# Transformer layer: attention and pooling branches, gating, layer norm, gated FFN

A Trainium2 kernel in Tile, and a series of changes to it. Each change is traced through the code, then its result is given.

Operands are split into a high and a low F32R part, and `mm3` forms each product with three matmuls into a PSUM bank of the eight-slot pool `ps`. Many weight blocks go through `seven`, a seven-product scheme that keeps running sums in `chain` and `low` and leaves its last Y product and its consumer in `pending` until the next `flush()`. Most weights stream through `fetch` into a ring of `RING = 5` slots, and `weights` runs up to `LEAD = 3` chunks ahead. After `w_out`, rows are normalised in `xs`, turned by `ln1_T` into `hT_hi` and `hT_lo`, passed through the gated FFN into `fT`, and multiplied by `w_fo` in seven products built on `fo_mm`. Tracked reads and writes order the engines, while `keep_in_program_order` and `issue_after` hold chosen instructions to the code's order.

## The inputs

The reference program's inputs, by name, type and shape:

~~~text
x: float32 [1, 512, 1024]
w_in: float32 [1, 1024, 4096]
rel_bias: float32 [8, 32]
w_pool_group: float32 [1, 4, 128, 128]
pool_scale: float32 [1, 512]
w_branch_attn: float32 [1, 512, 1024]
w_branch_pool: float32 [1, 512, 1024]
w_out: float32 [1, 1024, 1024]
ln1_g: float32 [1, 1024]
ln1_b: float32 [1, 1024]
w_ffn_in: float32 [1, 1024, 5632]
conv_w: float32 [1, 3, 2816]
conv_b: float32 [1, 2816]
w_ffn_out: float32 [1, 2816, 1024]
ln2_g: float32 [1, 1024]
ln2_b: float32 [1, 1024]
~~~

## The kernel

This version passes the check below. Parts that the changes do not touch are left out, as marked.

~~~python
import math
from contextlib import ExitStack
from functools import partial
import concourse.bass as bass
import concourse.tile as tile
from concourse import mybir
from concourse._compat import with_exitstack
F32 = mybir.dt.float32
F32R = mybir.dt.float32r
AF = mybir.ActivationFunctionType
ALU = mybir.AluOpType
PSUM = bass.MemoryType.PSUM
P = 128
S = 512
D = 1024
KT = D // P
NT = S // P
H = 8
DH = 64
DFF = 2816
NF = DFF // P
POOL_WINDOWS = (2, 4, 8, 16)
N_BUCKETS = 32
MAX_DISTANCE = 128
ALPHA = 2.0 ** 0.25
EPS = 1e-5
NEG = -1e30
STRIP = 640
PAD = 16
LEAD = 3
RING = 5
SLOT = D + 64
BESIDE = 2
TMP = 7
PLAIN = (3, 2)
WARM = (512,) * 7 + (128,) * 8
RAW = 1
KH = NF // 2
TAIL = 8
GSEVEN = 1
BRANCH = (("z", 0), ("z", 1), ("z", 2), ("br", 6), ("o", 0), ("o", 1), ("o", 2), ("br", 7))
SEVEN = tuple(range(1, NF))
BOTH = 4
HELD = 3
MX = 1
TURNS = (6, 6, 5)
COVER = 2
BEGUN = 3
AHEAD = {"A": 4, "X": 5, "D": 6}
EARLY = {("i", 1, "X"): 3, ("i", 1, "D"): 2, ("i", 2, "A"): 3, ("i", 2, "X"): 2, ("i", 2, "D"): 3, ("f", 3, "A"): 2}
SUMMED = (("i", 1),)
T3_DURING = (2, 0)
PRODUCTS = ("B11", "B21", "T1", "T2", "B22", "T3", "T4")
class InLine:
    def __init__(self, tc, engine):
        self.tc, self.engine, self.on = tc, engine, False
    def __getattr__(self, name):
        call = getattr(self.engine, name)
        def issue(*a, **kw):
            ins = call(*a, **kw)
            return self.tc.keep_in_program_order(ins) if self.on else ins
        return issue
@with_exitstack
def layer_kernel(ctx: ExitStack, tc: tile.TileContext, xT, x, w_v, w_c, rel_bias, invcnt, w_group,
                 pscale, w_br, w_out, lnr, w_fi, convp, w_fo, out):
    nc = tc.nc
    VEC, ACT, TEN = (InLine(tc, e) for e in (nc.vector, nc.scalar, nc.tensor))
    const = ctx.enter_context(tc.tile_pool(name="const", bufs=1))
    wp = ctx.enter_context(tc.tile_pool(name="wp", bufs=1))
    edge = ctx.enter_context(tc.tile_pool(name="edge", bufs=1, side="right"))
    edge.tile([P, 8], F32, name="edge_t")
    actp = ExitStack()
    act = actp.enter_context(tc.tile_pool(name="act", bufs=1, side="right"))
    ps = ctx.enter_context(tc.tile_pool(name="ps", bufs=8, space=PSUM))
    dram = ctx.enter_context(tc.tile_pool(name="dram", bufs=1, space=bass.MemoryType.DRAM))
    def bank(name):
        return ps.tile([P, S], F32, tag="ps", name=name)
    def flip(v):
        (pst, pn), (_, n) = v.ap
        return bass.AP(tensor=v.tensor, offset=v.offset + P - 1, ap=[[pst, pn], [P, n // P], [-1, P]])
    def split(hi, lo, src, copy=None):
        if copy:
            copy(hi, src)
        else:
            state["hi"] = ACT.activation(hi, src, AF.Copy)
        for then in state.pop("mid", ()):
            then()
        state["lo"] = VEC.tensor_tensor(lo, src, hi.bitcast(F32), op=ALU.subtract)
        return state["lo"]
# ... lines 90 to 94 left out
    def add(key, *tiles):
        at[key] = len(chunks)
        chunks.extend(tiles)
    def add_seven(key, *two, which="AXDY"):
        pair_of[key] = two
        for q in which:
            add((*key, q), (key, q))
# ... lines 102 to 132 left out
    def slot(i, n, near=False):
        o = BESIDE if near else 0
        return tuple(wp.tile([P, SLOT], F32R, tag=f"w{q}", name=f"w{q}{i}", bufs=RING)[:, o:o + n]
                     for q in ("hi", "lo"))
    state = {"next": 0, "limit": WO0 - 1}
    added = {}
    def fetch(pool=None, early=None):
        i = state["next"]
        state["next"] = i + 1
        for q, ahead in AHEAD.items():
            while coming[q]:
                key = coming[q][0]
                n, f = key
                lead_ = EARLY.get((n, f, q), ahead)
                if not homes.get((n, q)) or at[n, f, q] > i + (lead_ if q != "A" or (n, f - 1) in pair_of else 0):
                    break
                with ExitStack() as held:
                    if (n, f, q) == ("i", 1, "X"):
                        held.enter_context(tc.issue_after(state["neg"].ins))
                    if (n, f, q) in (("i", 1, "D"), ("i", 2, "A"), ("i", 2, "X"), ("i", 2, "D")):
                        held.enter_context(tc.issue_after(state["plain"].ins))
                    if (n, f, q) == ("i", 2, "X"):
                        held.enter_context(tc.issue_after(state["sum"].ins))
                    if (n, f, q) in (("f", COVER // 2 + 3, "X"), ("f", COVER // 2 + 3, "D")):
                        held.enter_context(tc.issue_after(state["A5"].ins))
                    fetch_raw(coming[q].pop(0), q)
        if isinstance(chunks[i], tuple):
            ready[i] = (fetch_fo if i >= FO0 else fetch_seven)(i, *chunks[i])
            return
        raw = wp.tile([P, D], F32, tag="wraw", name=f"wraw{i}", bufs=3)
        if pool is None:
            hi, lo = slot(i, D, i in plain)
        else:
            hi = pool.tile([P, D], F32R, name=f"whi{i}")
            lo = pool.tile([P, D], F32R, name=f"wlo{i}")
        parts = 2 if early else 1
        for c in range(parts):
            sl = slice(c * (D // parts), (c + 1) * (D // parts))
            (nc.scalar if early else nc.sync).dma_start(raw[:, sl], chunks[i][:, sl])
            split(hi[:, sl], lo[:, sl], raw[:, sl])
            if c == 0 and early:
                state["w0"] = raw[:, sl]
                early()
        ready[i] = (hi, lo)
# ... lines 177 to 179 left out
    def araw(f):
        return wp.tile([P, D], F32, tag="wraw", name=f"araw{f}", bufs=3)
# ... lines 182 to 202 left out
    def form_y(key, c):
        raw = raws[key, "A"]
        o = raw[:, :S] if c else raws[key, "X"][:, S:]
        VEC.tensor_tensor(raw[:, c * S:(c + 1) * S], o, raw[:, c * S:(c + 1) * S], op=ALU.add)
        half_sums[key] = c + 1
# ... lines 208 to 227 left out
    def half(name, sl):
        return w_fo[int(name[1]) - 1, 2 - int(name[2])][:, sl]
    def piece(c):
        return slice(c * D, min((c + 1) * D, KH * S))
    def fetch_fo(i, name, c):
# ... lines 233 to 237 left out
        else:
            raw = wp.tile([P, D], F32, tag="wraw", name=f"wraw{i}", bufs=3)[:, :n]
# ... lines 240 to 247 left out
    def weights(i):
        while state["next"] <= min(i + LEAD, state["limit"]):
            fetch()
        return ready[i]
    def mm3(out_, w, a, start, stop, pin=False, **kw):
        (wh, wl), (ah, al) = w, a
        ins = TEN.matmul(out_, wh, ah, start=start, stop=False, **kw)
        if pin:
            tc.keep_in_program_order(ins)
        TEN.matmul(out_, wh, al, start=False, stop=False, **kw)
        state["mm"] = TEN.matmul(out_, wl, ah, start=False, stop=stop, **kw)
    def split3(v, a):
        return tuple(t.rearrange("p (a c) -> p a c", a=a) for t in v)
    t1, t2 = slice(0, 256), slice(256, 512)
    k1, k2 = slice(0, 4), slice(4, 8)
    parts = ("nT1", "T3", "nT2", "T4")
    def flush():
        if pending:
            pending.pop()()
    def t_form(n, tt, b11, b12, b21, b22, cut=True, c=slice(0, 256)):
        if n in ("nT1", "T3"):
            v, a = {"nT1": (b11, b11), "T3": (b12, b22)}[n]
            VEC.tensor_tensor(v, a, b12, op=ALU.subtract)
        else:
            v, a = {"nT2": (b22, b11), "T4": (b21, b22)}[n]
            VEC.scalar_tensor_tensor(v, a, -1.0, v, op0=ALU.mult, op1=ALU.subtract)
        if cut:
            split(*(t[:, :, c] for t in tt[n]), v)
        return v
    def s_mm(key, q, part, act_, b, start, pin=False):
        wh, wl = split3(weights(at[(*key, q)]), 4 if q == "D" else KT)
        for k in range(4):
            mm3(b, (wh[:, 4 * part + k, :], wl[:, 4 * part + k, :]), (act_[0][:, k, :], act_[1][:, k, :]),
                start and k == 0, k == 3, pin and k == 0, skip_group_check=not start)
    def seven_a(key, whole, y):
        one = key[0] == "f"
        ba = bank(f"sa{key[0]}{key[1]}")
        bc = ba if one else bank(f"sc{key[0]}{key[1]}")
        s_mm(key, "A", 0, (whole[0][:, k1, t1], whole[1][:, k1, t1]), ba[:, 256:], True)
        if not one:
            ACT.activation(y, ba[:, 256:], AF.Copy)
        s_mm(key, "A", 1, (whole[0][:, k2, t1], whole[1][:, k2, t1]), bc[:, :256], not one)
        if one:
            ACT.activation(y, ba[:, 256:], AF.Copy)
        return ba, bc
    def seven(key, whole, tt, y, u, done, between=None, begun=None, turned=False):
        ba, bc = begun or seven_a(key, whole, y)
        bb = bank(f"sb{key[0]}{key[1]}")
        chain, low, c11 = ba[:, 256:], bb[:, :256], bc[:, :256]
        def b_(k, t):
            return whole[0][:, k, t], whole[1][:, k, t]
        flush()
        s_mm(key, "X", 0, tt["T3"], low, True)
        state["low"] = nc.scalar.activation(u[:, t2], low, AF.Copy, scale=-1.0 if turned else 1.0)
        s_mm(key, "Y", 0, tt["nT2"], chain, False)
        state["Y0"] = state["mm"]
        nc.scalar.activation(u[:, t1], chain, AF.Copy)
        s_mm(key, "D", 0, tt["T4"], low, False)
        nc.vector.tensor_tensor(u[:, t1], u[:, t1], low, op=ALU.add)
        if between:
            between()
        s_mm(key, "X", 1, tt["nT1"], chain, False, between or key == ("f", NF - 1))
        nc.vector.tensor_tensor(u[:, t2], u[:, t2], chain, op=ALU.subtract if turned else ALU.add)
        state["add"] = added[key] = nc.vector.tensor_tensor(ba[:, t1], y, c11, op=ALU.add)
        def close():
            s_mm(key, "Y", 1, b_(k2, t2), chain, False, between or key == ("f", NF - 1))
            done(ba, u)
        pending.append(close)
    xT_hi = act.tile([P, KT, S], F32R, tag="actT_hi", name="xT_hi")
    xT_lo = act.tile([P, KT, S], F32R, tag="actT_lo", name="xT_lo")
    keepp = ExitStack()
    keepz = keepp.enter_context(tc.tile_pool(name="keepz", bufs=1, reuse_waits="tile"))
    zT = keepz.tile([P, 4, S], F32, tag="zT", name="zT")
    quad = ExitStack()
    gq = quad.enter_context(tc.tile_pool(name="gq", bufs=1, side="right", reuse_waits="tile"))
    qraw = [gq.tile([P, D], F32, name=f"quad{n}") for n in range(4)]
    quads = [t.rearrange("p (k t) -> p k t", k=4) for t in qraw]
    gX, gD = gq.tile([P, D], F32, name="gX"), gq.tile([P, S], F32, name="gD")
    attn = ExitStack()
    av = attn.enter_context(tc.tile_pool(name="av", bufs=3, side="right", reuse_waits="tile"))
    strips = {}
    pooling = ExitStack()
    pb = pooling.enter_context(tc.tile_pool(name="pb", bufs=1, side="right", reuse_waits="tile"))
    wg = pb.tile([P, 4, P], F32, name="wg")
    phase = ExitStack()
    pw = phase.enter_context(tc.tile_pool(name="pw", bufs=1, reuse_waits="tile"))
    ti = {n: tuple(pw.tile([P, 4, 256], F32R, name=f"i{n}_{q}") for q in ("hi", "lo")) for n in parts}
    xr = [pw.tile([P, 4, S], F32, name=f"xr{n}") for n in range(2)]
    small = const.tile([P, 24], F32, name="small")
    eps_t, dummy = small[:, 0:1], small[:, 1:2]
    mv = small[:, 2:2 + 2 * NT].rearrange("p (a b) -> p a b", b=2)
    rstd = small[:, 2 + 2 * NT:2 + 4 * NT].rearrange("p (a b) -> p a b", b=2)
    nc.gpsimd.memset(eps_t, EPS)
    nc.scalar.activation(dummy, eps_t, AF.Copy)
    wb_ = bank("warm_ps")
    for w in WARM:
        nc.tensor.matmul(wb_[:, :w], *(nc.const_aps.tensor(1.0, [P, n], mybir.dt.bfloat16) for n in (P, w)),
                         start=True, stop=True)
    def load_x(kt, xk, c=slice(0, S), copy=None):
        state["x"] = nc.sync.dma_start(xk[:, c], xT[kt * P:(kt + 1) * P, c])
        state["xlo"] = split(xT_hi[:, kt, c], xT_lo[:, kt, c], xk[:, c], copy)
    for kt in range(KT):
        xk = xr[kt // 4][:, kt % 4, :]
        if kt == 0:
            load_x(kt, xk, slice(0, 256), nc.vector.tensor_copy)
            fetch(early=lambda: load_x(kt, xk, slice(256, 512), nc.vector.tensor_copy))
        else:
            load_x(kt, xk)
# ... lines 356 to 359 left out
    rel = pb.tile([H, N_BUCKETS], F32, name="rel")
    nc.sync.dma_start(rel, rel_bias)
    cinv = pb.tile([P, PAD], F32, name="cinv")
    nc.sync.dma_start(cinv, bass.AP(tensor=invcnt.tensor, offset=invcnt.offset, ap=[[0, P], [1, PAD]]))
    psc = pb.tile([P, 4], F32, name="psc")
    nc.sync.dma_start(psc, pscale)
    cvp = const.tile([P, NF, 4], F32, name="cvp")
    nc.sync.dma_start(cvp, convp)
    ident = const.tile([P, P], F32, name="ident")
# ... lines 369 to 373 left out
    F_d = dram.tile([H, STRIP], F32, name="F_d")
    def load_strip(h):
        strips[h] = av.tile([P, S], F32, tag="strip", name=f"strip{h}", bufs=4)
        nc.gpsimd.dma_start(strips[h], bass.AP(tensor=F_d.tensor, offset=F_d.offset + h * STRIP,
                                               ap=[[1, P], [1, S]]))
    def make_table():
        F_sb = av.tile([P, S], F32, tag="strip", name="F_sb", bufs=4)
# ... lines 381 to 394 left out
    def write_table(F_sb):
        nc.gpsimd.dma_start(F_d[:, :S], F_sb[:H, :])
    def write_end():
        neg = av.tile([P, S], F32, tag="strip", name="neg", bufs=4)
        nc.vector.memset(neg[:H, :STRIP - S], NEG)
        state["neg"] = nc.sync.dma_start(F_d[:, S:], neg[:H, :STRIP - S])
    state["limit"] = 3
    vv = av.tile([P, NT, H * DH], F32, name="vv", bufs=1)
# ... lines 403 to 424 left out
    QK = {}
    def split_heads(p, *behind):
        qh, ql, kh, kl = QK[p] = [av.tile([P, S], F32R, tag=t, name=f"{t}_{p}", bufs=1)
# ... lines 428 to 435 left out
    def pool_sum(j, b, sign=1.0, eng=None):
        eng = eng or nc.gpsimd
        w = POOL_WINDOWS[j]
        pt = pb.tile([P, PAD + S], F32, tag="tmp", name=f"pt{j}", bufs=TMP)
# ... lines 440 to 442 left out
        while sh < w:
            nxt = pb.tile([P, PAD + S], F32, tag="tmp", name=f"pw{j}_{sh}", bufs=TMP)
# ... lines 445 to 460 left out
    def pool_out(j):
        b = bank(f"zb{j}")
        nc.tensor.matmul(b, wg[:, j, :], dif[j], start=True, stop=True)
        nc.scalar.activation(zT[:, j, :], b, AF.Copy, scale=psc[:, j:j + 1])
# ... lines 465 to 501 left out
    def heads_done(p, ba):
        raw_q[p] = qraw[p][:, :S]
        state["copy"] = nc.scalar.activation(raw_q[p], ba, AF.Copy)
# ... lines 505 to 536 left out
    def maxima(h, dst, behind):
        pp = aw.tile([P, 10 * P], F32, tag="pp", name=f"pp{h}")
        nm = aw.tile([P, NT], F32, tag="nm", name=f"nm{h}")
        rs = aw.tile([P, NT], F32, tag="rs", name=f"rs{h}")
# ... lines 541 to 550 left out
    def softmax(h):
        pp, nm, rs = Ps[h]
        for i in range(NT):
            n = (i + 1) * P
            exps[h] = nc.scalar.activation(pp[:, offs[i]:offs[i] + n], pp[:, offs[i]:offs[i] + n], AF.Exp,
                                           bias=nm[:, i:i + 1], accum_out=rs[:, i:i + 1])
# ... lines 557 to 566 left out
    begun = {}
    def own(n):
        return xr[1][:, 2, n % 2 * 256:n % 2 * 256 + 256]
    def begin(n):
        begun[n] = seven_a(("i", n), (xT_hi, xT_lo), own(n))
        flush()
    def first_scores():
# ... lines 574 to 577 left out
        aw = attn.enter_context(tc.tile_pool(name="aw", bufs=4, side="right", reuse_waits="tile"))
# ... lines 579 to 612 left out
    keep = keepp.enter_context(tc.tile_pool(name="keep", bufs=1, reuse_waits="tile"))
    gates = keep.tile([P, H, S], F32, name="gates")
    oT_lo = keep.tile([P, 4, S], F32R, name="oT_lo")
    zT_hi = keep.tile([P, 4, S], F32R, name="zT_hi")
    zT_lo = keep.tile([P, 4, S], F32R, name="zT_lo")
    ap = attn.enter_context(tc.tile_pool(name="ap", bufs=2, reuse_waits="tile"))
# ... lines 619 to 621 left out
    def turned(h):
        if h not in PTs:
            PTs[h] = ap.tile([P, 8 * P], F32, tag="PT", name=f"PT{h}", bufs=3)
            if h < H - 2:
                PTc[h] = gates[:, H - 1, h % 2 * 256:h % 2 * 256 + 256]
            elif h == H - 2:
                PTc[h] = ap.tile([P, 2 * P], F32, tag="PTc", name="PTc", bufs=1)
            else:
                PTc[h] = ap.tile([P, 8 * P], F32, tag="PT", name="PTd", bufs=3)[:, :2 * P]
        return Ps[h][0], PTs[h]
    def behind_maxima(h):
        held = ExitStack()
        if h + 2 < H:
            held.enter_context(tc.issue_after(nms[h + 2].ins))
        return held
# ... lines 637 to 688 left out
    branch = {}
    def br_mm(f, br, b=None, ks=range(4), pin=False):
        key, o = (("br", f), 4 * br) if f >= 6 else (("oz"[br], f // 2), f % 2 * 4)
        wh, wl = split3(weights(at[key]), KT)
        b = b or bank(f"br{f}_{br}")
        for k in ks:
            src = (zT_hi[:, k, :], zT_lo[:, k, :]) if br else (oT_hi[:, k, :], oT_lo[:, k, :])
            mm3(b, (wh[:, o + k, :], wl[:, o + k, :]), src, k == 0, k == 3, pin and k == ks[0])
        return b
    def early_fetch(h, limit):
        state["limit"] = limit
        n = min(h + 3 - h % 2, H - 1)
        with ExitStack() as held:
            for ins in (nms[n], exps.get(n, exps[n - 1]), *copies.get(h, copies.get(h - 1, ()))):
                held.enter_context(tc.issue_after(ins.ins))
            weights(limit)
    def early_branch(f):
        t = branch[f, 1] = gates[:, 2 * GSEVEN + f, :]
        nc.vector.tensor_copy(t, br_mm(f, 1))
# ... lines 708 to 714 left out
    for h in range(H):
# ... lines 716 to 755 left out
        if h == 0:
# ... lines 757 to 759 left out
            oT_hi = keepz.tile([P, 4, S], F32R, tag="zT", name="oT_hi")
# ... lines 761 to 776 left out
    bp = bra.enter_context(tc.tile_pool(name="bp", bufs=1, reuse_waits="tile"))
    more = bp.tile([P, 7, S], F32, name="more")
    product = bp.tile([P, S], F32, name="product")
    second = bp.tile([P, D], F32, name="second")
# ... lines 781 to 784 left out
    gx = quad.enter_context(tc.tile_pool(name="gx", bufs=1, reuse_waits="tile"))
    tg = {"nT1": tuple(gx.tile([P, 4, 256], F32R, name=f"gnT1_{q}") for q in ("hi", "lo"))}
    gx.tile([P, 256], F32, name="gx_gap")
    for n in parts[1:]:
        tg[n] = tuple(gx.tile([P, 4, 256], F32R, name=f"g{n}_{q}") for q in ("hi", "lo"))
# ... lines 790 to 794 left out
    def merged(f, a, b):
        nc.gpsimd.tensor_tensor(a, b, a, op=ALU.add)
        mts[f] = a
# ... lines 798 to 800 left out
    for n, (f, br) in enumerate(order):
# ... lines 802 to 809 left out
        else:
            t = branch[f, br] = unused.pop(0)
            nc.scalar.activation(t, b, AF.Copy)
        if n and forms:
            with tc.issue_after(state["o"][1].ins):
                t_form(forms.pop(0), tg, *quads)
            if not forms:
                homes["g", "X"] = lambda f: (gX, second, qraw[1])[(f - GSEVEN) % 3]
                homes["g", "D"] = lambda f: (gD, qraw[3][:, :S], qraw[3][:, S:])[(f - GSEVEN) % 3]
    with tc.issue_after(state["acc"].ins):
        for f in range(GSEVEN):
            merged(f, gslot[f], gslot[8 + f])
            unused += [gslot[8 + f], branch[f, 1]]
    def gate_done(f, ba, u):
        if f < KT - 1:
            for br, v, scale in ((0, ba, 1.0), (1, u, -1.0)):
                nc.scalar.activation(v, v, AF.Sigmoid, scale=scale)
                nc.vector.tensor_tensor(branch[f, br], branch[f, br], v, op=ALU.mult)
            merged(f, branch[f, 0], branch[f, 1])
            unused.append(branch[f, 1])
        else:
            for br, v, scale in ((0, ba, 1.0), (1, u, -1.0)):
                gslot[8 * br + f] = unused.pop(0)
                nc.scalar.activation(gslot[8 * br + f], v, AF.Sigmoid, scale=scale)
    last_bank = []
    def first_half():
        last_bank.append(br_mm(KT - 1, 1, None, range(2), True))
    for f in range(GSEVEN, KT):
        if f == KT - 1:
            state["limit"] = WO0 + HELD - 1
        own = slice(f % 2 * 256, f % 2 * 256 + 256)
        seven(("g", f), (xT_hi, xT_lo), tg, product[:, own], qraw[0][:, f % 2 * S:(f % 2 + 1) * S],
              lambda ba, u, f=f: gate_done(f, ba, u), first_half if f == KT - 1 else None)
    bz = br_mm(f, 1, last_bank[0], range(2, 4), True)
    flush()
    quad.close()
    ext = actp.enter_context(tc.tile_pool(name="ext", bufs=1, side="right"))
    mx_hi = act.tile([P, KT, S], F32R, tag="actT_hi", name="mx_hi")
    mx_lo = act.tile([P, KT, S], F32R, tag="actT_lo", name="mx_lo")
    for k in range(KT - 1):
        split(mx_hi[:, k, :], mx_lo[:, k, :], mts[k])
        if k == MX:
            state["mx"] = state["hi"], state["lo"]
    for br, b in ((1, bz), (0, br_mm(f, 0, pin=True))):
        nc.vector.tensor_tensor(gslot[8 * br + f], gslot[8 * br + f], b, op=ALU.mult)
    merged(f, gslot[f], gslot[8 + f])
    split(mx_hi[:, f, :], mx_lo[:, f, :], mts[f])
    bra.close()
    keepp.close()
    hw = ctx.enter_context(tc.tile_pool(name="hw", bufs=1, reuse_waits="tile"))
    xs = hw.tile([P, NT, D], F32, name="xs")
    def load_rows(i):
        nc.gpsimd.dma_start(xs[:, i, :], x[i * P:(i + 1) * P, :])
    load_rows(0)
    def ln_rows(r, *rows):
        for n, t in enumerate(rows):
            nc.gpsimd.dma_start(t, bass.AP(tensor=lnr.tensor, offset=lnr.offset + (r + n) * D, ap=[[0, P], [1, D]]))
        nc.scalar.activation(rows[0], rows[0], AF.Copy, scale=-0.5) if r == 0 else nc.gpsimd.tensor_scalar(rows[0], rows[0], -0.5, None, op0=ALU.mult)
        return rows
    third = hw.tile([P, 2, D], F32, name="third")
    lnb = ln_rows(0, third[:, 0, :], third[:, 1, :])
    for i in range(1, NT):
        load_rows(i)
    ypool = ctx.enter_context(tc.tile_pool(name="ypool", bufs=1, reuse_waits="tile"))
    ypair = ypool.tile([P, D], F32, name="y")
    ytiles = [ypair[:, j * S:(j + 1) * S] for j in range(2)]
    hTp = ctx.enter_context(tc.tile_pool(name="hTp", bufs=1, reuse_waits="tile"))
    hT_hi = hTp.tile([P, KT, S], F32R, name="hT_hi")
    hT_lo = hTp.tile([P, KT, S], F32R, name="hT_lo")
    hr = ExitStack()
    hraw = hr.enter_context(tc.tile_pool(name="hr", bufs=1, reuse_waits="tile")).tile([P, KT, S], F32, name="hraw")
    own = hr.enter_context(tc.tile_pool(name="ra", bufs=1, reuse_waits="tile"))
    owned = {1: own.tile([P, D], F32, name="own1"), 2: own.tile([P, D], F32, name="own2")}
    homes["f", "A"] = lambda f: owned.get(f) or araw(f)
    st = const.tile([P, NT, 4, 6], F32, name="st")
    def add_residual(i, c0, c1, b):
        sl = xs[:, i, c0:c1]
        VEC.scalar_tensor_tensor(sl, sl, ALPHA, b, op0=ALU.mult, op1=ALU.add)
        for q in range(c0 // 256, c1 // 256):
            VEC.bn_stats(st[:, i, q, :], xs[:, i, q * 256:(q + 1) * 256])
    def moments(i):
        mu, var = mv[:, i, 0:1], mv[:, i, 1:2]
        VEC.bn_aggr(mv[:, i, :], st[:, i].rearrange("p a b -> p (a b)"))
        ACT.activation(rstd[:, i, 0:1], var, AF.Sqrt, bias=eps_t)
        shifted = st[:, i, 0, 0:1]
        VEC.tensor_scalar(shifted, var, EPS, None, op0=ALU.add)
        return mu, shifted
    def invert(i, var, pin=lambda ins: ins):
        r, t = rstd[:, i, 0:1], rstd[:, i, 1:2]
        pin(VEC.reciprocal(r, r))
        pin(VEC.scalar_tensor_tensor(t, r, var, r, op0=ALU.mult, op1=ALU.mult))
        pin(VEC.scalar_tensor_tensor(t, t, 3.0, r, op0=ALU.subtract, op1=ALU.mult))
        return t
    def centre(i, c, mu, src=None):
        return VEC.scalar_tensor_tensor(xs[:, i, c], xs[:, i, c] if src is None else src, mu, lnb[0][:, c],
                                              op0=ALU.subtract, op1=ALU.mult)
    def rescale(i, c, r):
        return VEC.scalar_tensor_tensor(xs[:, i, c], xs[:, i, c], r, lnb[1][:, c], op0=ALU.mult, op1=ALU.add)
    left, right, most, rest = (slice(a, b) for a, b in ((0, 512), (512, D), (512, 768), (768, D)))
    def row_moments(i, junk):
        mu, var = mv[:, i, 0:1], mv[:, i, 1:2]
        nc.scalar.activation(junk, xs[:, i, :], AF.Copy, accum_out=mu)
        nc.scalar.activation(mu, mu, AF.Copy, scale=-1.0 / D)
        nc.scalar.activation(junk, xs[:, i, :], AF.Square, bias=mu, accum_out=var)
        nc.scalar.activation(rstd[:, i, 0:1], var, AF.Sqrt, bias=eps_t, scale=1.0 / D)
    def row_out(i):
        mu, var = mv[:, i, 0:1], mv[:, i, 1:2]
        nc.vector.scalar_tensor_tensor(xs[:, i, :], xs[:, i, :], mu, lnb[0], op0=ALU.add, op1=ALU.mult)
        nc.vector.tensor_scalar(var, var, 1.0 / D, EPS, op0=ALU.mult, op1=ALU.add)
        return i, invert(i, var)
    def scale_out(i):
        mu, var = moments(i)
        centre(i, slice(0, D), mu)
        return i, invert(i, var)
    def scaled(i, r):
        nc.scalar.activation(xs[:, i, :], xs[:, i, :], AF.Copy, scale=r)
        nc.gpsimd.dma_start(out[i * P:(i + 1) * P, :], xs[:, i, :], accum_op=ALU.add)
    def finish(i, b):
# ... lines 928 to 942 left out
        pin(centre(i, rest, mu, b))
        pin(rescale(i, rest, r))
        nc.sync.dma_start(out[i * P:(i + 1) * P, rest], xs[:, i, rest])
    def ln1_vec(i, wb):
# ... lines 947 to 954 left out
    turnedT = {}
    def ln1_T(i):
        bk = turnedT[i] = [bank(f"ht{i}_{e}") for e in range(2)]
        for kt in range(KT):
            for e in range(2):
                half = slice(e * DH, (e + 1) * DH)
                ins = nc.tensor.transpose(bk[e][:, kt * DH:(kt + 1) * DH], xs[half, i, kt * P:(kt + 1) * P],
                                          ident[half, half])
                tc.keep_in_program_order(ins)
    def halves(i):
        for e in range(2):
            yield slice(i * P + e * DH, i * P + (e + 1) * DH), turnedT[i][e].rearrange("p (a c) -> p a c", a=KT)
    def T_hi(i):
        for t, v in halves(i):
            ACT.activation(hT_hi[:, :, t], v, AF.Copy)
    def T_lo(i):
        for t, v in halves(i):
            state["lo"] = VEC.tensor_tensor(hT_lo[:, :, t], v, hT_hi[:, :, t].bitcast(F32), op=ALU.subtract)
    def T_raw(i):
        for t, v in halves(i):
            ACT.activation(hraw[:, :, t], v, AF.Copy)
    def wo_mm(wb, i, k, pin=False):
        wh, wl = ready[WO0 + k]
        t = slice(i * P, (i + 1) * P)
        for n in range(2):
            c = slice(n * 512, (n + 1) * 512)
            mm3(wb[n], (mx_hi[:, k, t], mx_lo[:, k, t]), (wh[:, c], wl[:, c]), k == 0, k == KT - 1, pin and n == 0)
    wb = {i: [bank(f"wo{i}_{n}") for n in range(2)] for i in range(2)}
    for k in range(KT):
        while state["next"] < min(WO0 + KT, WO0 + k + 1 + LEAD):
            with tc.issue_after(state["mx"][0].ins), tc.issue_after(state["mx"][1].ins):
                fetch(ext)
        for i in range(2 if k < BOTH else 1):
            wo_mm(wb[i], i, k)
    for k in range(BOTH, KT):
        wo_mm(wb[1], 1, k, k == BOTH)
    state["limit"] = FI0 + RING - HELD - 1
    ln1_vec(0, wb[0])
    while state["next"] <= state["limit"]:
        fetch()
    ln1_vec(1, wb[1])
    VEC.on = ACT.on = TEN.on = True
    wb[2] = [bank(f"wo2_{n}") for n in range(2)]
    for k in range(KT):
        wo_mm(wb[2], 2, k, k in TURNS[:2])
        for n in range(2):
            if k + 1 == TURNS[n]:
                ln1_T(n)
    wb[3] = [bank(f"wo3_{n}") for n in range(2)]
    for k in range(TURNS[2]):
        wo_mm(wb[3], 3, k)
    def stats(i, *between):
        between = list(between)
        for n in range(2):
            add_residual(i, n * 512, (n + 1) * 512, wb[i][n])
            if between:
                between.pop(0)()
        return moments(i)
    def more():
        state["limit"] += 1
        fetch()
    T_hi(0)
    T_lo(0)
# ... lines 1018 to 1025 left out
    for c in (left, right):
        rescale(2, c, r)
    ln1_T(2)
    for k in range(TURNS[2], KT):
        wo_mm(wb[3], 3, k, k == TURNS[2])
    while state["next"] < at["f", ahead_[-1], "A"] + 1:
        more()
    def fi_mm(j, b, t, pin=False):
        wh, wl = split3(weights(at["f", j // 2, "au"[j % 2]]), KT)
        for kt in range(KT):
            mm3(b[:, t], (wh[:, kt, :], wl[:, kt, :]), (hT_hi[:, kt, t], hT_lo[:, kt, t]), kt == 0, kt == KT - 1,
                pin and kt == 0)
    def gate_begin(j, a):
        y = ytiles[j % 2]
        ACT.activation(y, a, AF.Identity, bias=cvp[:, j, 3:4], scale=cvp[:, j, 2:3])
        VEC.scalar_tensor_tensor(y[:, 1:], a[:, :S - 1], cvp[:, j, 1:2], y[:, 1:], op0=ALU.mult, op1=ALU.add)
        VEC.scalar_tensor_tensor(y[:, 2:], a[:, :S - 2], cvp[:, j, 0:1], y[:, 2:], op0=ALU.mult, op1=ALU.add)
    def gate_end(j, u, sign=None):
        y = ytiles[j % 2]
        state["gelu"] = ACT.activation(y, y, AF.Gelu)
# ... lines 1046 to 1050 left out
        if j >= KH:
            state["merged"] = nc.gpsimd.dma_start(fT[:, j - KH, t2], fT[:, j, t2], accum_op=ALU.add)
    def gated(j, a, u, sign=None):
        gate_begin(j, a)
        gate_end(j, u, sign)
    def side(kh, c, t):
        return fT[:, kh * KH + c.start:kh * KH + c.stop, t]
    def side_split(n, c, src):
        split(*sd[n % 2][c.start // 4], src)
    actp.close()
    fw = ctx.enter_context(tc.tile_pool(name="fw", bufs=1, side="right", reuse_waits="tile"))
    fT = fw.tile([P, NF, S], F32, name="fT")
    sp = ctx.enter_context(tc.tile_pool(name="sp", bufs=1, side="right", reuse_waits="tile"))
    tt = {n: tuple(sp.tile([P, 4, 256], F32R, name=f"{n}_{q}") for q in ("hi", "lo"))
          for n in ("T3", "nT2", "T4")}
    sp1 = ExitStack()
    sp1_ = sp1.enter_context(tc.tile_pool(name="sp1", bufs=1, side="right", reuse_waits="tile"))
    tt["nT1"] = tuple(sp1_.tile([P, 4, 256], F32R, name=f"nT1_{q}") for q in ("hi", "lo"))
    NC = (KH + 1) // 2
    cuts = [slice(k, min(k + 4, KH)) for k in range(0, KH, 4)]
    def in_form(n, q, m):
        return tt[n][q][:, :m, :]
# ... lines 1073 to 1076 left out
    def x_home(f):
        if f in tail:
            return fT[:, tail[f]:tail[f] + 2, :].rearrange("p a c -> p (a c)")
        return xraw[f % 2]
    def d_home(f):
        return fT[:, tail[f] + 2, :] if f in tail else draw[:, f % 2 * S:(f % 2 + 1) * S]
# ... lines 1083 to 1087 left out
    def first(f):
        n = min(tail.values()) - 1 - f // 2 % 2
        return fT[:, n, f % 2 * 256:f % 2 * 256 + 256]
    def forms(i):
        c = slice(i % 2 * P, i % 2 * P + P)
        a, b = (slice(o + c.start, o + c.stop) for o in (0, 256))
        for n in parts:
            t_form(n, tt, *(hraw[:, k, t] for k in (k1, k2) for t in (a, b)), c=c)
    def form(n, i):
        c = slice(i % 2 * P, i % 2 * P + P)
        a, b = (slice(o + c.start, o + c.stop) for o in (0, 256))
        blocks = [hraw[:, k, t] for k in (k1, k2) for t in (a, b)]
        v = t_form(n, tt, *blocks, cut=False)
        hi, lo = (t[:, :, c] for t in tt[n])
        highs[n, i] = lambda: ACT.activation(hi, v, AF.Copy)
        lows[n, i] = lambda: VEC.tensor_tensor(lo, v, hi.bitcast(F32), op=ALU.subtract)
    highs, lows = {}, {}
    def turn(i, *names):
        for n in names:
            form(n, i)
    def high(i, *names):
        for n in names:
            highs[n, i]()
    def low(i, *names):
        for n in names:
            lows[n, i]()
# ... lines 1114 to 1122 left out
    def begin_seven(n):
        begun[ahead_[n]] = seven_a(("f", ahead_[n]), (hT_hi, hT_lo), first(ahead_[n]))
# ... lines 1125 to 1132 left out
    def half_sum(n, c):
        form_y(("f", ahead_[n]), c)
# ... lines 1135 to 1167 left out
    xu = ctx.enter_context(tc.tile_pool(name="xu", bufs=1, reuse_waits="tile"))
    xraw = [xu.tile([P, D], F32, name=f"xraw{n}") for n in range(2)]
    draw = xu.tile([P, D], F32, name="draw")
    p1 = xu.tile([P, S], F32, name="p1")
    tw = [xu.tile([P, D], F32, name=f"tw{n}") for n in range(2)]
    tw += [xraw[(NF - 2) % 2], xraw[(NF - 1) % 2], p1]
    t3 = [xu.tile([P, S], F32, name="t3_end")]
    def load_walk(*which):
        for c in which:
            state["walk"] = nc.sync.dma_start(tw[c], half("B11", piece(c)))
    class Begun:
        def __init__(self, f):
            self.key, self.f, self.y, self.u = ("f", f), f, first(f), fT[:, f, :]
            self.ba, bb = begun[f][0], bank(f"sb{f}")
            self.chain, self.low = self.ba[:, 256:], bb[:, :256]
        def x0(self):
            s_mm(self.key, "X", 0, tt["T3"], self.low, True)
            ACT.activation(self.u[:, t2], self.low, AF.Copy, scale=-1.0)
        def y0(self):
            s_mm(self.key, "Y", 0, tt["nT2"], self.chain, False)
            ACT.activation(self.u[:, t1], self.chain, AF.Copy)
        def d(self):
            s_mm(self.key, "D", 0, tt["T4"], self.low, False)
        def u1(self):
            VEC.tensor_tensor(self.u[:, t1], self.u[:, t1], self.low, op=ALU.add)
        def x1(self):
            s_mm(self.key, "X", 1, tt["nT1"], self.chain, False)
        def u2(self):
            VEC.tensor_tensor(self.u[:, t2], self.u[:, t2], self.chain, op=ALU.subtract)
        def sum(self):
            added[self.key] = VEC.tensor_tensor(self.ba[:, t1], self.y, self.ba[:, t1], op=ALU.add)
        def y1(self):
            s_mm(self.key, "Y", 1, (hT_hi[:, k2, t2], hT_lo[:, k2, t2]), self.chain, False)
        def close(self):
            self.y1()
            self.sum()
            gated(self.f, self.ba, self.u, -1.0)
    before, beginning, ending = None, None, None
    for f in ahead_:
        now = Begun(f)
        now.x0()
        if beginning:
            beginning()
        if f > ahead_[0]:
            more()
        if before:
            before.y1()
        now.y0()
        now.d()
        now.u1()
        if before:
            before.sum()
        now.x1()
        if f < ahead_[-1]:
            more()
        now.u2()
        if f < ahead_[-1]:
            more()
        if ending:
            ending()
        if not before:
            half_sum(2, 0)
            half_sum(2, 1)
        if before:
            beginning = partial(gate_begin, before.f, before.ba)
            ending = partial(gate_end, before.f, before.u, -1.0)
        else:
            beginning = partial(gate_begin, 0, hb[0])
            ending = partial(gate_end, 0, hb[1])
        before = now
    beginning()
    ending()
    VEC.on = ACT.on = TEN.on = False
    pending.append(before.close)
    state["limit"] = len(chunks) - 1
    for f in SEVEN[BEGUN:]:
        y = first(f) if f in tail else p1[:, f % 2 * 256:f % 2 * 256 + 256]
        if f == NF - 2:
            with tc.issue_after(state["D", ("f", f - 1)].ins):
                load_walk(0, 1)
        elif f == NF - 1:
            load_walk(2)
        seven(("f", f), (hT_hi, hT_lo), tt, y, fT[:, f, :], lambda ba, u, f=f: gated(f, ba, u, -1.0),
              turned=f < KH)
    sp1.close()
    sq = ctx.enter_context(tc.tile_pool(name="sq", bufs=1, side="right", reuse_waits="tile"))
    tw.insert(4, sq.tile([P, D], F32, name="tw4"))
    t3.insert(0, sq.tile([P, D], F32, name="t3_0"))
    load_walk(3, 4, 5)
    for c in cuts:
        side_split(0, c, side(0, c, t1))
    t3[1:1] = [draw, third[:, 0, :], third[:, 1, :], ypair]
    def form(to, a, b, op, turn=None):
        def do(c):
            to_, a_, b_ = (side(kh, c, t) for kh, t in (to, a, b))
            if turn:
                nc.vector.scalar_tensor_tensor(to_, a_, turn, b_, op0=ALU.mult, op1=op)
            else:
                nc.vector.tensor_tensor(to_, a_, b_, op=op)
        return do
    a11, a12, a21, a22 = (0, t1), (1, t1), (0, t2), (1, t2)
    sums_ = {3: form(a11, a21, a11, ALU.subtract, -1.0),
             4: form(a12, a11, a12, ALU.subtract, -1.0),
# ... lines 1271 to 1281 left out
    def load_t3(c):
        with tc.issue_after(state["load"].ins):
            nc.sync.dma_start(t3[c], half("B22", piece(c)))
    def operands(n, i, k):
        wh, wl = ready[FO0 + n * NC + k // 2]
        o = (k % 2) * S
        t = slice(i * P, (i + 1) * P)
        return tuple(v[:, k % 4, t] for v in sd[n % 2][k // 4]), wh[:, o:o + S], wl[:, o:o + S]
    def fo_mm(n, b, i, k, start, stop, c=slice(0, S), skip=False, pin=False):
        a, wh, wl = operands(n, i, k)
        mm3(b, a, (wh[:, c], wl[:, c]), start, stop, pin, skip_group_check=skip)
    def product(n, bs, start=True):
        for k in range(KH):
            if n == 0 and k == 4:
                flush()
                with tc.issue_after(state["gelu"].ins):
                    nc.scalar.activation(dummy, cvp[:, 0, :1], AF.Sqrt, bias=eps_t, scale=0.0)
            if k % 2 == 0:
                weights(FO0 + n * NC + k // 2)
            if k % 4 == 1:
                prep(n, cuts[k // 4])
            if n == T3_DURING[0] and k % 2:
                load_t3(k // 2)
                if k // 2 == NC - 2:
                    load_t3(NC - 1)
            for i in range(2):
                fo_mm(n, bs[i], i, k, start and k == 0, k == KH - 1, skip=not start, pin=n == 0 and k in (0, 4) and i == 0)
    def gather(i, c0, c1, b, sign, first, last):
        sl = xs[:, i, c0:c1]
        if first:
            nc.vector.scalar_tensor_tensor(sl, sl, ALPHA, b, op0=ALU.mult,
                                           op1=ALU.add if sign > 0 else ALU.subtract)
        else:
            nc.vector.tensor_tensor(sl, sl, b, op=ALU.add if sign > 0 else ALU.subtract)
        if last and i > 1:
            for q in range(c0 // 256, c1 // 256):
                nc.vector.bn_stats(st[:, i, q, :], xs[:, i, q * 256:(q + 1) * 256])
    def gather_all(bs, *parts):
        for i in range(2):
            for row, col, sign, first, last in parts:
                gather(2 * row + i, col * S, (col + 1) * S, bs[i], sign, first, last)
    bank_a, bank_d, bank_e = ([bank(f"fo{q}{i}") for i in range(2)] for q in "ade")
    bank_b = [bank(f"fob{i}") for i in range(2)]
    product(0, bank_a)
    with tc.issue_after(state["gated"].ins):
        gather_all(bank_a, (0, 1, 1, True, False))
    product(1, bank_b)
    gather_all(bank_b, (0, 1, 1, False, True))
    product(2, bank_d)
    gather_all(bank_d, (1, 0, -1, True, False))
    product(3, bank_a, False)
    gather_all(bank_a, (1, 0, -1, False, False), (1, 1, 1, True, False), (0, 0, -1, True, False))
    product(4, bank_d, False)
    gather_all(bank_d, (0, 0, -1, False, True))
    with tc.issue_after(state["merged"].ins):
        lnb = ln_rows(2, *(wp.tile([P, D], F32, tag="wraw", name=f"row{n}", bufs=3) for n in range(2)))
# ... lines 1338 to 1347 left out
    with tc.issue_after(summed.ins):
        gather(2, 0, S, bank_e[0], -1, False, True)
        gather(2, S, D, bank_e[0], 1, False, False)
        for q in range(2):
# ... lines 1352 to 1354 left out
    def last_mm(k, c):
        fo_mm(6, cut[c], 1, k, k == 0 and not c, k == KH - 1, slice(c * 256, (c + 1) * 256), c > 0, True)
# ... lines 1357 to 1390 left out
def kernel(x, w_in, rel_bias, w_pool_group, pool_scale, w_branch_attn, w_branch_pool, w_out, ln1_g, ln1_b,
# ... lines 1392 to 1398 left out
    def cols(w):
        k, n = w.shape
        return c(w.reshape(k // P, P, n // P, P).transpose(2, 1, 0, 3)).reshape(n // P, P, k)
    def branches(*two):
        w = cols(np.concatenate(two, axis=0)).reshape(KT, P, 2, D // 2)
        half = {"o": 0, "z": 1}
        tiles = [w[j].reshape(P, D) if n == "br" else np.concatenate([w[2 * j + e, :, half[n]] for e in range(2)], axis=1)
                 for n, j in BRANCH]
        return c(np.stack(tiles))
# ... lines 1408 to 1428 left out
    args = {n: nc.dram_tensor(f"in_{n}", a.shape, mybir.dt.from_np(a.dtype), kind="ExternalInput").ap()
            for n, a in arrays.items()}
    out = nc.dram_tensor("out_0", (S, D), F32, kind="ExternalOutput").ap()
# ... lines 1432 to 1436 left out
~~~

## The check

Each version is built for the chip and then run in the instruction-level simulator with its race detector on. The run must end, and the outputs must be finite and agree with the reference within bounds. A version can fail by a data race (a PSUM bank conflict among them), a semaphore race, a deadlock, NaN or inf, wrong values, a read of memory that it has not written, or a refusal by the build. The simulator fills memory that was never written with NaN and refuses most reads of bytes that still belong to an earlier tile. Tile gives a tile its slot at its first write; tiles of one tag take their slots in the order in which the code first writes them, while other ready work may be reordered; a deadlock over slots is found when the kernel is built.

## Change 1, to the kernel above

~~~diff
--- before.py
+++ after.py
@@ -43,7 +43,7 @@
 BOTH = 4
 HELD = 3
 MX = 1
-TURNS = (6, 6, 5)
+TURNS = (5, 6, 5)
 COVER = 2
 BEGUN = 3
 AHEAD = {"A": 4, "X": 5, "D": 6}
@@ -310,7 +310,7 @@
         nc.vector.tensor_tensor(u[:, t2], u[:, t2], chain, op=ALU.subtract if turned else ALU.add)
         state["add"] = added[key] = nc.vector.tensor_tensor(ba[:, t1], y, c11, op=ALU.add)
         def close():
-            s_mm(key, "Y", 1, b_(k2, t2), chain, False, between or key == ("f", NF - 1))
+            s_mm(key, "Y", 1, b_(k2, t2), chain, False, between)
             done(ba, u)
         pending.append(close)
     xT_hi = act.tile([P, KT, S], F32R, tag="actT_hi", name="xT_hi")
@@ -1256,6 +1256,9 @@
     load_walk(3, 4, 5)
     for c in cuts:
         side_split(0, c, side(0, c, t1))
+    flush()
+    with tc.issue_after(state["gelu"].ins):
+        nc.scalar.activation(dummy, cvp[:, 0, :1], AF.Sqrt, bias=eps_t, scale=0.0)
     t3[1:1] = [draw, third[:, 0, :], third[:, 1, :], ypair]
     def form(to, a, b, op, turn=None):
         def do(c):
@@ -1292,10 +1295,6 @@
         mm3(b, a, (wh[:, c], wl[:, c]), start, stop, pin, skip_group_check=skip)
     def product(n, bs, start=True):
         for k in range(KH):
-            if n == 0 and k == 4:
-                flush()
-                with tc.issue_after(state["gelu"].ins):
-                    nc.scalar.activation(dummy, cvp[:, 0, :1], AF.Sqrt, bias=eps_t, scale=0.0)
             if k % 2 == 0:
                 weights(FO0 + n * NC + k // 2)
             if k % 4 == 1:
@@ -1305,7 +1304,7 @@
                 if k // 2 == NC - 2:
                     load_t3(NC - 1)
             for i in range(2):
-                fo_mm(n, bs[i], i, k, start and k == 0, k == KH - 1, skip=not start, pin=n == 0 and k in (0, 4) and i == 0)
+                fo_mm(n, bs[i], i, k, start and k == 0, k == KH - 1, skip=not start, pin=n == 0 and k == 3 and i == 0)
     def gather(i, c0, c1, b, sign, first, last):
         sl = xs[:, i, c0:c1]
         if first:
~~~

The change runs the first row's transposes one step earlier, moves the last `flush()` and the `Sqrt` activation ahead of `product(0)`, and alters which matmuls are pinned. Two things are to be checked: whether the moved `flush()` still runs the last `close` before anything reads its part of `fT`, and whether the `ps` banks that `ln1_T(0)` takes can be freed without waiting for a later pinned matmul.

Each `seven` calls `flush()` once and then appends one `close`, so after the loop `pending` holds the `close` of f = 21. Its `gated` works on `fT[:, 21, :]`, and the `merged` DMA adds into `fT[:, 10, t2]`. Of `fT`, the lines between loop and `flush()` read only `side(0, c, t1)`: rows 0 to 10, columns 0 to 255. Those share no byte with row 21 or with row 10's columns 256 to 511. `product(0)` and its `prep` calls follow. The unpinned Y matmuls write `chain` inside `ba`, which `gate_begin` reads, so that dependency orders them.

At k = 4, when `ln1_T(0)` comes, `wb[0]`, `wb[1]` and `wb[2]` hold at most six `ps` banks, and its two make eight. Any other bank belongs to the gate stage, whose accessors all stand earlier. `TEN.on` is True, so the order is wo2 at k = 0 to 4, the transposes, then k = 5; nothing the transposes need comes from k = 5 or later. The matmul pinned at k = 3 in `product(0)` also stands after all that it reads.

Verdict: it passes the check.

Result: the version passed the check.

## Change 2, to the kernel above

~~~diff
--- before.py
+++ after.py
@@ -43,7 +43,7 @@
 BOTH = 4
 HELD = 3
 MX = 1
-TURNS = (6, 6, 5)
+TURNS = (5, 6, 5)
 COVER = 2
 BEGUN = 3
 AHEAD = {"A": 4, "X": 5, "D": 6}
@@ -997,9 +997,8 @@
     wb[2] = [bank(f"wo2_{n}") for n in range(2)]
     for k in range(KT):
         wo_mm(wb[2], 2, k, k in TURNS[:2])
-        for n in range(2):
-            if k + 1 == TURNS[n]:
-                ln1_T(n)
+        if k + 1 in TURNS[:2]:
+            ln1_T(TURNS.index(k + 1))
     wb[3] = [bank(f"wo3_{n}") for n in range(2)]
     for k in range(TURNS[2]):
         wo_mm(wb[3], 3, k)
~~~

The change sets the first entry of `TURNS` to 5 and replaces the inner loop around `ln1_T` by a lookup with `TURNS.index`. Two things are to be checked: whether `TURNS.index(k + 1)` yields each of rows 0 and 1 exactly once, and whether the earlier transposes of row 0 read `xs` after `ln1_vec(0)` and find free `ps` banks.

`TURNS[:2]` is (5, 6), and k + 1 runs from 1 to 8. At k = 4 `TURNS.index(5)` gives 0, because `index` returns the first match although the third entry is also 5. At k = 5 `TURNS.index(6)` gives 1. No other k passes the `in` test, so rows 0 and 1 are each turned once. The pin argument becomes true at k = 5 and 6, but `TEN.on` already keeps every matmul there in program order.

`ln1_vec(0, wb[0])` is called before `wb[2]` is made, and `wb[0]` receives all eight k steps in the loop before that. The transposes read `xs[half, 0, ...]`, so they wait for the row's earlier writes, none of which needs a wo2 matmul. First writes come in the order wo0, wo1, wo2, ht0, ht1, wo3. Up to ht0 that is 2 + 2 + 2 + 2 = 8 banks, the size of `ps`. ht1 and wo3 then reuse the banks of wo0 and wo1, whose consumers were called earlier. The closing set wo2, ht0, ht1, wo3 is eight as well.

Verdict: it passes the check.

Result: the version passed the check.

## Change 3, on top of change 1

~~~diff
--- before.py
+++ after.py
@@ -306,11 +306,11 @@
         nc.vector.tensor_tensor(u[:, t1], u[:, t1], low, op=ALU.add)
         if between:
             between()
-        s_mm(key, "X", 1, tt["nT1"], chain, False, between or key == ("f", NF - 1))
+        s_mm(key, "X", 1, tt["nT1"], chain, False, between)
         nc.vector.tensor_tensor(u[:, t2], u[:, t2], chain, op=ALU.subtract if turned else ALU.add)
         state["add"] = added[key] = nc.vector.tensor_tensor(ba[:, t1], y, c11, op=ALU.add)
         def close():
-            s_mm(key, "Y", 1, b_(k2, t2), chain, False, between)
+            s_mm(key, "Y", 1, b_(k2, t2), chain, False, between or key == ("f", NF - 1))
             done(ba, u)
         pending.append(close)
     xT_hi = act.tile([P, KT, S], F32R, tag="actT_hi", name="xT_hi")
@@ -1295,6 +1295,10 @@
         mm3(b, a, (wh[:, c], wl[:, c]), start, stop, pin, skip_group_check=skip)
     def product(n, bs, start=True):
         for k in range(KH):
+            if n == 0 and k == 4:
+                flush()
+                with tc.issue_after(state["gelu"].ins):
+                    nc.scalar.activation(dummy, cvp[:, 0, :1], AF.Sqrt, bias=eps_t, scale=0.0)
             if k % 2 == 0:
                 weights(FO0 + n * NC + k // 2)
             if k % 4 == 1:
~~~

The change moves the last seven's pin from its second X product to its second Y product, and adds a `flush()` and a `Sqrt` activation inside `product(0)`. Two things are to be checked: whether `pending` is handled so that the last `close` runs exactly once, and whether the unpinned X matmuls still add into `chain` before `u` and the pinned Y matmuls use it.

The gate stage ends with a `flush()`, after which `pending.append(before.close)` adds one entry. Every later `seven` pops one and appends one, so a single `close`, that of f = 21, is left after the loop. The `flush()` ahead of `product(0)` pops it. At k = 4 the added `flush()` meets `if pending:` with an empty list and issues nothing. The second `Sqrt` writes `dummy` again, behind the same `state["gelu"]`, and no result depends on it.

`chain` is `ba[:, 256:]`. The X matmuls write it with start False, the vector instruction on `u[:, t2]` reads it, and the Y matmuls of `close` write it afterwards. The read waits for the X writes and the Y writes wait for the read, so tracked dependencies on one bank fix the order with no pin on X. The Trainium skill's PSUM page says that a matmul without `first_mm` adds where the bit is set, so `chain` keeps its sum. The pinned Y matmul waits only on lines that stand before it, and the next pin is at k = 3 of `product(0)`.

Verdict: it passes the check.

Result: the version passed the check.

## Change 4, on top of change 1

~~~diff
--- before.py
+++ after.py
@@ -306,7 +306,7 @@
         nc.vector.tensor_tensor(u[:, t1], u[:, t1], low, op=ALU.add)
         if between:
             between()
-        s_mm(key, "X", 1, tt["nT1"], chain, False, between or key == ("f", NF - 1))
+        s_mm(key, "X", 1, tt["nT1"], chain, False, between)
         nc.vector.tensor_tensor(u[:, t2], u[:, t2], chain, op=ALU.subtract if turned else ALU.add)
         state["add"] = added[key] = nc.vector.tensor_tensor(ba[:, t1], y, c11, op=ALU.add)
         def close():
@@ -997,9 +997,8 @@
     wb[2] = [bank(f"wo2_{n}") for n in range(2)]
     for k in range(KT):
         wo_mm(wb[2], 2, k, k in TURNS[:2])
-        for n in range(2):
-            if k + 1 == TURNS[n]:
-                ln1_T(n)
+        if k + 1 in TURNS[:2]:
+            ln1_T(TURNS.index(k + 1))
     wb[3] = [bank(f"wo3_{n}") for n in range(2)]
     for k in range(TURNS[2]):
         wo_mm(wb[3], 3, k)
~~~

The change drops the pin on the last seven's second X product and chooses the `ln1_T` row with `TURNS.index`. Two things are to be checked: whether tracked dependencies alone keep the X and Y matmuls into `chain` and its readers in order, with `tt["nT1"]` read before its space is reused, and whether `TURNS.index(k + 1)` yields rows 0 and 1 once each.

In the last seven the lines on `chain` after `seven_a` are: Y0 writes it, `nc.scalar.activation(u[:, t1], chain, AF.Copy)` reads it, X1 writes, the vector instruction on `u[:, t2]` reads, and Y1 in `close` writes. `gate_begin` then reads all of `ba`. Each neighbouring pair is a write and a read of the same bank, so tracked dependencies give this order without a pin. X1 also reads `tt["nT1"]`, two tiles of 4 × 256 × 4 = 4096 bytes per partition. `sp1.close()` lets `sq` take the space for `tw4` and `t3_0`. A tile's release depends on all its accessors, so `load_walk(3, 4, 5)` writes `tw4` only once X1 has read any bytes it takes over. X1 waits for nothing that is issued later.

`TURNS` is (5, 6, 5). `TURNS.index(5)` at k = 4 returns 0, the first of the two fives, and `TURNS.index(6)` at k = 5 returns 1. All other values of k + 1 fail the `in TURNS[:2]` test, so `ln1_T(0)` and `ln1_T(1)` run once each, in row order.

Verdict: it passes the check.

Result: the version passed the check.

## Change 5, on top of change 4

~~~diff
--- before.py
+++ after.py
@@ -306,7 +306,7 @@
         nc.vector.tensor_tensor(u[:, t1], u[:, t1], low, op=ALU.add)
         if between:
             between()
-        s_mm(key, "X", 1, tt["nT1"], chain, False, between)
+        s_mm(key, "X", 1, tt["nT1"], chain, False, between or key == ("f", NF - 1))
         nc.vector.tensor_tensor(u[:, t2], u[:, t2], chain, op=ALU.subtract if turned else ALU.add)
         state["add"] = added[key] = nc.vector.tensor_tensor(ba[:, t1], y, c11, op=ALU.add)
         def close():
@@ -1303,7 +1303,7 @@
                 if k // 2 == NC - 2:
                     load_t3(NC - 1)
             for i in range(2):
-                fo_mm(n, bs[i], i, k, start and k == 0, k == KH - 1, skip=not start, pin=n == 0 and k == 3 and i == 0)
+                fo_mm(n, bs[i], i, k, start and k == 0, k == KH - 1, skip=not start, pin=n == 0 and k in (0, 3) and i == 0)
     def gather(i, c0, c1, b, sign, first, last):
         sl = xs[:, i, c0:c1]
         if first:
~~~

The change pins the last seven's second X product again and pins the first matmul of `product(0)` at `k` 0 as well as 3. Two things are to be checked: whether the pinned matmuls can all issue in program order without a cycle over `ps` or weight slots, and whether the unpinned Y matmuls of the last `close` still complete `chain` before `gated` reads `ba`.

From the last seven to `product(0)` the pinned matmuls are, in code order, the first of X1 for f = 21, then `fo_mm` at k = 0 and at k = 3, both with i = 0. X1 writes `ba`, a bank that its own seven already holds. `bank_a` brings two first writes. Any other bank still in use belongs to f = 21 or to an earlier stage, and every access to those stands before `product(0)` because `flush()` ran there. At k = 2 `weights(FO0 + 1)` reaches chunk FO0 + 4, so the ring of five holds FO0 to FO0 + 4. Chunks below FO0 have had their matmuls issued, Y1 included. No pinned matmul waits on a later line.

`close` issues 4 × 3 = 12 Y matmuls into `chain`, which is `ba[:, 256:]`, and then calls `gated`. `gate_begin` reads the 512 columns of `ba` with `ACT.activation(y, a, AF.Identity, ...)`, and its two vector steps read `a[:, :S - 1]` and `a[:, :S - 2]`. These reads depend on all twelve writes, so `chain` is complete whether or not its matmuls are pinned.

Verdict: it passes the check.

Result: the version passed the check.
